# A change to a kernel

A Trainium2 kernel in raw Bass. Each change is traced through the code before it is run; then its result is given, and at the end why.

## The inputs

From the reference program:

~~~python
D_MODEL = 1024
BATCH = 1
SEQ = 512
DEPTH = 2
EPS = 1e-6
A_WIDTH = 256
A_GROUPS = 4
A_GROUP_DIM = A_WIDTH // A_GROUPS
A_CHUNK = 128
MLA_HEADS = 8
Q_LORA = 384
KV_LORA = 256
QK_NOPE = 64
QK_ROPE = 32
V_DIM = 64
QK_DIM = QK_NOPE + QK_ROPE
ROPE_THETA = 10000.0
Q_BLOCK = 128
POOL_WINDOWS = (2, 4, 8, 16)
C_WIDTH = 256
C_GROUP = C_WIDTH // len(POOL_WINDOWS)
N_BRANCH = 3
SPLITS = (A_WIDTH, 2 * A_WIDTH, 2 * A_WIDTH + Q_LORA, 2 * A_WIDTH + Q_LORA + KV_LORA,
          2 * A_WIDTH + Q_LORA + KV_LORA + QK_ROPE,
          2 * A_WIDTH + Q_LORA + KV_LORA + QK_ROPE + C_WIDTH)
IN_COLS = SPLITS[-1] + N_BRANCH * D_MODEL
PEER_HEADS = 8
N_KEYS = 128
N_EXPERTS = N_KEYS * N_KEYS
PEER_DKEY = 256
PEER_HALF = PEER_DKEY // 2
PEER_TOPK = 16
PEER_BLOCK = 128
kernel_name = "hybrid_gated_mixers_peer_trunk"
_drawn_inputs = setup_inputs
def setup_inputs(seed: int = 0) -> dict:
    key = jax.random.key(seed)
    ks = jax.random.split(key, 24)
    f32 = jnp.float32
    nrm = lambda k, shape, s: jax.random.normal(k, shape, f32) * s
    L, D = DEPTH, D_MODEL
    x = nrm(ks[0], (BATCH, SEQ, D), 1.0)
    c = nrm(ks[1], (BATCH, D), 1.0)
    offs = jax.random.randint(ks[2], (BATCH, 1), 0, 4096, dtype=jnp.int32)
    positions = (offs + jnp.arange(SEQ, dtype=jnp.int32)[None, :]).astype(jnp.int32)
    return {
        "x": x,
        "c": c,
        "positions": positions,
        "w_mod": nrm(ks[3], (L, D, 6 * D), 0.5 * D ** -0.5),
        "b_mod": nrm(ks[4], (L, 6 * D), 0.02),
        "w_in": nrm(ks[5], (L, D, IN_COLS), D ** -0.5),
        "w_s": nrm(ks[6], (L, A_GROUPS, A_CHUNK, A_CHUNK), A_CHUNK ** -0.5),
        "b_s": 1.0 + nrm(ks[7], (L, A_GROUPS, A_CHUNK), 0.02),
        "q_norm": 1.0 + nrm(ks[8], (L, Q_LORA), 0.02),
        "w_uq": nrm(ks[9], (L, Q_LORA, MLA_HEADS * QK_DIM), Q_LORA ** -0.5),
        "kv_norm": 1.0 + nrm(ks[10], (L, KV_LORA), 0.02),
        "w_ukv": nrm(ks[11], (L, KV_LORA, MLA_HEADS * (QK_NOPE + V_DIM)), KV_LORA ** -0.5),
        "w_pool": nrm(ks[12], (L, len(POOL_WINDOWS), C_GROUP, C_GROUP), C_GROUP ** -0.5),
        "pool_scale": 1.0 + nrm(ks[13], (L, C_WIDTH), 0.02),
        "w_a": nrm(ks[14], (L, A_WIDTH, D), A_WIDTH ** -0.5),
        "w_b": nrm(ks[15], (L, MLA_HEADS * V_DIM, D), (MLA_HEADS * V_DIM) ** -0.5),
        "w_c": nrm(ks[16], (L, C_WIDTH, D), C_WIDTH ** -0.5),
        "w_o": nrm(ks[17], (L, D, D), D ** -0.5),
        "w_pq": nrm(ks[18], (L, D, PEER_HEADS * PEER_DKEY), D ** -0.5),
        "sub_keys": nrm(ks[19], (L, PEER_HEADS, 2, N_KEYS, PEER_HALF), PEER_HALF ** -0.5),
        "u_tab": nrm(ks[20], (L, N_EXPERTS, D), D ** -0.5),
        "v_tab": nrm(ks[21], (L, N_EXPERTS, D), 0.5),
        "final_norm": 1.0 + nrm(ks[22], (D,), 0.02),
    }
def setup_inputs(seed=0):
    import zlib
    import numpy as np
    out = dict(_drawn_inputs(seed))
    spreads = {}
    factors = {'b_s': 7.287, 'q_norm': 8.0, 'kv_norm': 8.0, 'pool_scale': 6.129, 'final_norm': 2.831}
    for name, (base, spread) in spreads.items():
        noise = np.random.default_rng([zlib.crc32(name.encode()), seed]).standard_normal(out[name].shape)
        drawn = base * np.exp(spread * noise) if base else spread * noise
        out[name] = __import__('jax').numpy.asarray(drawn.astype(out[name].dtype))
    for name, factor in factors.items():
        out[name] = (out[name] * factor).astype(out[name].dtype)
    return out
~~~

## The kernel

This version passes the check below. Parts that the changes do not touch are left out, as marked.

~~~python
from concourse import bass, mybir
from concourse.alu_op_type import AluOpType as ALU
import numpy as np
ACT = mybir.ActivationFunctionType
AX = mybir.AxisListType.X
F32 = mybir.dt.float32
F32R = mybir.dt.float32r
I32 = mybir.dt.int32
U32 = mybir.dt.uint32
BF16 = mybir.dt.bfloat16
ds = bass.ds
P = 128
DEPTH = 2
D = 1024
KC = D // P
S = 512
TT = S // P
EPS = 1e-6
HEADS, NOPE, ROPE, VD = 8, 64, 32, 64
QK = NOPE + ROPE
HALF = ROPE // 2
Q_LORA, KV_LORA = 384, 256
WINDOWS = (2, 4, 8, 16)
SCALE = 1.0 / float(np.sqrt(QK))
NEG = -3.0e38
PH, TOPK, NKEYS = 8, 16, 128
TB = 32
DB = 3
SD = DB * P
NTB = SD // TB
AG = 4
GT = 8
# ... lines 33 to 35 left out
UR, VR = 6, 8
QT = 4
# ... lines 38 to 43 stand in the diff
FLIPPED = (P_KR, P_ZV, P_ZV + 1, P_ZP, P_ZP + 1)
N_FLIP = len(FLIPPED)
T_U = 8
N_T = PH * (2 + T_U)
REST = 8
BLK_U = 4
# ... lines 50 to 55 left out
M_V = M_R2 + REST
M_ALL = M_V + P
# ... lines 58 to 60 left out
N_BANKED = M_V // 2
RAW, RING = 4, 4
LEAD = 2
# ... lines 64 to 101 left out
    for two in ((("ya", 0), ("ya", 1)), (("ya", 2), ("ya", 3)), (("win", 0), ("win", 1)),
                (("pool", 0), ("pool", 1)), (("win", 2), ("win", 3)), (("pool", 2), ("pool", 3))):
# ... lines 104 to 136 left out
assert QUADS_AT + PER_QUAD * QUADS == P
MADE_AT = {}
for q in range(QUADS):
# ... lines 140 to 171 stand in the diff
    top_of = [nc.sbuf_base + -nc.sbuf_base % 32]
    def sb(name, shape, dt=F32, at=None):
        size = (2 if dt == BF16 else 4) * int(np.prod(shape[1:]))
        size += -size % 32
        off = top_of[0] if at is None else at
        if at is None:
            top_of[0] += size
        return nc.alloc_sbuf_tensor_at(name, shape, dt, offset=off)
    x_sb = sb("x_sb", [P, KC, S])
    mov_at = top_of[0]
    mov = sb("mov", [P, 2, KC, S], F32R)
    vrow = sb("vrow", [P, VR, D], at=mov_at)
    raw = sb("raw", [P, RAW, KC, P])
    whl = sb("whl", [P, RING, 2, KC, P], F32R)
    mod = sb("mod_cols", [P, N_MOD])
    bmod = sb("bmod", [P, N_MOD])
    c_act = sb("c_act", [P, D])
    fin = sb("fin", [P, KC])
    ident = sb("ident", [P, P])
    identr = sb("identr", [P, P], F32R)
    lbase = sb("lbase", [P, 1])
    ones = sb("ones", [P, P])
    causal = sb("causal", [P, P])
    ident16 = sb("ident16", [P, P], BF16)
# ... lines 196 to 201 stand in the diff
    pscale = sb("pscale", [P, 2])
    bn6 = sb("bn6", [P, TT, 6])
# ... lines 204 to 211 left out
    sq = sb("sq", [P, 2, S])
    root = sb("root", [P, S])
    free = top_of[0]
# ... lines 215 to 219 left out
    y_at = top_of[0]
    y = sb("y", [P, KC, S])
    ukv = sb("ukv", [P, 2, HEADS * (NOPE + VD)], at=y_at)
    tok = sb("tok", [P, 2, HEADS, QK], at=y_at + 8192)
    lat_at = top_of[0]
    lat = sb("lat", [P, 5, S])
    wsT = sb("wsT", [P, 4, P], at=lat_at)
# ... lines 227 to 230 left out
    uq = sb("uq", [P, 3, HEADS * QK], at=gst_at)
# ... lines 232 to 239 left out
    wpl = sb("wpl", [P, 2, 64])
    ht_at = top_of[0]
    ytmp = sb("ytmp", [P, 2, S])
    ht = sb("ht", [P, 2, S], at=ht_at)
# ... lines 244 to 267 left out
    keys = sb("keys", [P, 2 * PH, P])
# ... lines 269 to 293 left out
    pos_i = sb("pos_i", [P, TT], I32, at=free)
    pos_f = sb("pos_f", [P, TT], at=free + 32)
    frq = sb("frq", [P, HALF], at=free + 64)
    ang = sb("ang", [P, TT, HALF], at=free + 256)
# ... lines 298 to 312 stand in the diff
    c_ready, identr_made = sem("c_ready"), sem("identr_made")
# ... lines 314 to 320 stand in the diff
    ln_var, ln_root, ln_ready = sem("ln_var"), sem("ln_root"), sem("ln_ready")
    proj_ready, tok_act, tok_dve = sem("proj_ready"), sem("tok_act"), sem("tok_dve")
# ... lines 323 to 350 left out
    v_done, x_added = sem("v_done"), sem("x_added")
    out_ready, out_done = sem("out_ready"), sem("out_done")
    dve_step, setup_step = sem("dve_step"), sem("setup_step")
    def raw_n(m):
        return RAW_OF[("m", m)] if m < M_T else N_HEAD + m - M_T
    def wait_raw(eng, l, m, more=0):
        n = raw_n(m)
        eng.wait_ge(raw_in[n % RAW], l * (16 * RAW_USES) + more * (16 // RAW) + 16 * (n // RAW + 1))
    def split_hi(act, l, m, more=0):
        wait_raw(act, l, m, more)
        act.wait_ge(gemm_done, 1 + l * M_ALL + more + max(m - RING + 1, 0))
        nc.scalar.copy(whl[:, m % RING, 0], raw[:, raw_n(m) % RAW]).then_inc(hi_done, 1)
    def banked(m, l, more_half=0):
        return bank_free[m % 2], 1 + l * N_BANKED + more_half + m // 2 + 1
    def split_lo(dve, l, m, more=0):
        dve.wait_ge(hi_done, l * M_ALL + more + m + 1)
        nc.vector.tensor_tensor(whl[:, m % RING, 1], raw[:, raw_n(m) % RAW],
                                whl[:, m % RING, 0].bitcast(F32), ALU.subtract).then_inc(lo_done, 1)
    def gemm(pe, l, m, src=mov, more=0, more_half=0, rows=None, chunks=range(KC), cols=S):
        pe.wait_ge(lo_done, 1 + l * M_ALL + more + m + 1)
        pe.wait_ge(bank_free[m % 2], 1 + l * N_BANKED + more_half + m // 2)
        w = whl[:, m % RING]
        for k in chunks:
            if rows:
                pe.wait_ge(rows[0], rows[1] + k + 1)
            o = ps[:, m % 2, :cols]
            nc.tensor.matmul(o, w[:, 0, k], src[:, 0, k, :cols], start=(k == 0), stop=False)
            nc.tensor.matmul(o, w[:, 0, k], src[:, 1, k, :cols], start=False, stop=False)
# ... lines 379 to 384 stand in the diff
    SQ_H1, SQ_LAT, SQ_H2, SQ_ALL = 0, KC, KC + 5, 2 * KC + 5
    def square(act, l, q, src):
        act.wait_ge(sq_used, 1 + l * SQ_ALL + max(q - 1, 0))
        nc.scalar.activation(sq[:, q % 2], src, ACT.Square).then_inc(sq_ready, 1)
    def sum_squares(pe, l, q, bank, first, last):
        pe.wait_ge(sq_ready, l * SQ_ALL + q + 1)
# ... lines 391 to 396 stand in the diff
    SSQ_BANK = (2, 2, 3, 2)
    def take_root(act, l, k, width):
# ... lines 399 to 408 stand in the diff
    block.__enter__()
    primed = [gemm_done, lo_done, *bank_free, sq_used, flip_used, tok_act, tok_dve, turn_act, turn_dve, side_out,
# ... lines 411 to 413 left out
    def _(sp):
        for signal in primed:
            sp.sem_inc(signal, 1)
        for signal in (gmm_done, stage_ready):
            sp.sem_inc(signal, 1)
        sp.sem_inc(dot_done, UR)
        sp.sem_inc(quad_done, 2)
        def load(l, n, src, freed=None):
            slot = n % RAW
            if freed is None:
                if n < RAW:
                    sp.wait_ge(lo_done, 1 + l * M_ALL)
                else:
                    kind, i = ORDER[n - RAW]
                    if kind == "mod":
                        sp.wait_ge(mod_done, l * N_MODX + i - MOD_FIRST + 1)
                    else:
                        sp.wait_ge(lo_done, 1 + l * M_ALL + i + 1)
            sp.dma_start(raw[:, slot], src).then_inc(raw_in[slot], 16)
# ... lines 433 to 442 stand in the diff
            for n, (kind, i) in enumerate(ORDER):
                if kind == "mod":
                    src = w_mod[ds(l * N_MOD + i, 1)].rearrange("o p (k c) -> p (o k) c", k=KC)
                elif i < M_ABC:
# ... lines 447 to 453 left out
            with sp.Fori(0, PH // 2) as two:
                for n in range(2 * (2 + T_U)):
# ... lines 456 to 458 left out
                    sp.wait_ge(lo_done, 1 + l * M_ALL + two * (2 * (2 + T_U)) + (M_T + n - RAW + 1))
                    load(l, N_HEAD + n, src, freed=True)
            def run(first_m, first_a, times, table):
                settle(sp)
                with sp.Fori(0, times) as i:
                    for j in range(4):
                        sp.wait_ge(lo_done, 1 + l * M_ALL + i * 4 + (first_m + j - RAW + 1))
# ... lines 466 to 468 left out
        for c in range(KC):
            sp.wait_ge(out_ready, c + 1)
            sp.dma_start(out[:, c], x_sb[:, c]).then_inc(out_done, 16)
# ... lines 472 to 482 stand in the diff
        nc.gpsimd.memset(causal[:], 0.0)
        nc.gpsimd.memset(ident[:], 0.0).then_inc(consts_made, 1)
        pool.wait_ge(consts_made, 1)
# ... lines 486 to 489 left out
        nc.gpsimd.iota(iota[:], [[1, P]], base=0, channel_multiplier=0,
                       allow_small_or_imprecise_dtypes=True).then_inc(consts_made, 1)
        pool.wait_ge(consts_made, 2)
        for half in range(2):
# ... lines 494 to 513 stand in the diff
                    pool.wait_ge(mid_in, l * (16 * N_MID) + 16 * N_MID)
                    settle(pool)
                    nc.gpsimd.affine_select(out=wsT[:], in_=wsT[:], compare_op=ALU.is_ge, fill=0.0, base=0,
# ... lines 517 to 526 left out
                settle(pool)
                pool.dma_start(gst[:, j % 6], gate_d[j]).then_inc(gate_in[j % 6], 16)
# ... lines 529 to 535 stand in the diff
                               g_d[n].rearrange("p b x -> p (b x)")).then_inc(gt_in[n % 2], 16)
            def load_h(a):
# ... lines 538 to 586 left out
            pool.wait_ge(gemm_done, 1 + l * M_ALL + M_V)
            pool.wait_ge(idv_ready, l + 1)
            for j in range(P):
# ... lines 590 to 598 left out
                if j == DOTS_V:
                    gather_v(0)
                    gather_v(1)
                    pool.wait_ge(dot_done, UR + l * SLOTS + SLOTS)
# ... lines 603 to 608 stand in the diff
                    load_mod(i + 1)
    @block.tensor
# ... lines 611 to 629 stand in the diff
                    for t in range(TT):
                        mm = nc.tensor.transpose(ps[:, 7, t * P:(t + 1) * P],
                                                 ytmp[:, i % 2, t * P:(t + 1) * P], ident[:])
                    mm.then_inc(flipped, 1)
                elif kind == "ssq":
                    if i == 0:
                        pe.wait_ge(root_ready, l * 4 + 1)
                    sum_squares(pe, l, SQ_LAT + i, 2 if i < 3 else 3, i in (0, 3), i in (2, 4))
                elif kind == "proj":
                    t = i % TT
                    if i == 0:
                        pe.wait_ge(params_in, l * (16 * N_PARAMS) + 16 * N_PARAMS)
# ... lines 642 to 645 left out
                    w, ks, first, width = (uq, 3, 0, HEADS * QK) if i < TT else (ukv, 2, 3, HEADS * (NOPE + VD))
                    for c0 in range(0, width, S):
                        c1 = min(c0 + S, width)
                        for k in range(ks):
                            mm = nc.tensor.matmul(flat[:, c0:c1], lat[:, first + k, t * P:(t + 1) * P],
# ... lines 651 to 717 left out
                elif kind == "pv":
# ... lines 719 to 722 left out
                    for j in range(t + 1):
                        for b in range(2):
                            h = 2 * two + b
                            mm = nc.tensor.matmul(ps[64 * b:64 * b + 64, 6 + two % 2, t * P:(t + 1) * P],
# ... lines 727 to 733 left out
            for i in range(KC):
                m = M_ABC + i
                pe.wait_ge(lo_done, 1 + l * M_ALL + m + 1)
                pe.wait_ge(bank_free[m % 2], 1 + l * N_BANKED + m // 2)
                w = whl[:, m % RING]
                for n, k in enumerate(Y_ORDER):
                    if i == 0:
                        pe.wait_ge(mov_ready, l * 3 * KC + KC + n + 1)
                    b = (0, 0, 1, 1, 1, 1, 2, 2)[k]
                    first, last = k in (0, 2, 6), k in (1, 5, 7)
# ... lines 744 to 746 left out
                    mm = nc.tensor.matmul(o, w[:, 1, k], mov[:, 0, k], start=False, stop=last)
                mm.then_inc(gemm_done, 1)
            for i in range(KC):
                gemm(pe, l, M_WO + i, src=mrg, rows=(merged_lo, l * KC) if i == 0 else None)
# ... lines 751 to 765 stand in the diff
                            pe.wait_ge(keys_in, l * 16 + 16)
                        pe.wait_ge(*banked(m - 2, l, two * (2 + T_U)))
                        pe.wait_ge(score_used, 1 + l * 2 * PH + two * 4 + (2 * h + side))
                        for t in range(TT):
                            mm = nc.tensor.matmul(ps[:, 2 + side, t * P:(t + 1) * P],
# ... lines 771 to 773 left out
                        mm.then_inc(score_ready, 1)
# ... lines 775 to 779 left out
            for c in range(KC):
                o = ps[:, 4 + c // 4, c % 4 * P:(c % 4 + 1) * P]
                nc.tensor.matmul(o, mov[:, 0, c, SD:], identr[:], start=True, stop=False)
                mm = nc.tensor.matmul(o, mov[:, 1, c, SD:], identr[:], start=False, stop=True)
            mm.then_inc(htok_turned, 1)
            for n in range(REST):
                gemm(pe, l, M_R1 + n, cols=SD)
                if n == SEL_AT:
# ... lines 788 to 790 left out
                    for b, src in ((2, sel1), (3, sel2), (4, topv)):
                        for t in range(TT if b < 4 else DB):
                            mm = nc.tensor.transpose(ps[:, b, t * P:(t + 1) * P],
# ... lines 794 to 861 left out
            for c in range(KC):
# ... lines 863 to 865 left out
                bank = c % 4 * 2 + c // 4
# ... lines 867 to 877 stand in the diff
        nc.scalar.copy(ident16[:], ident[:])
        nc.scalar.copy(causal16[:], causal[:])
# ... lines 880 to 905 stand in the diff
                    bank = ps[:, i % 2]
                    act.wait_ge(gemm_done, 1 + l * M_ALL + i + 1)
                    if i < P_KR:
                        square(act, l, SQ_LAT + i, bank)
                        nc.scalar.copy(lat[:, i], bank).then_inc(bank_free[i % 2], 1)
                    elif i in FLIPPED:
# ... lines 912 to 914 left out
                        if P_ZV <= i < P_ZU:
                            ins = nc.scalar.activation(ytmp[:, f % 2], bank, ACT.Gelu_apprx_tanh)
                        else:
                            ins = nc.scalar.copy(ytmp[:, f % 2], bank)
                        ins.then_inc(bank_free[i % 2], 1)
                    elif i < P_ZP:
                        nc.scalar.activation(ug[:, i - P_ZU], bank, ACT.Gelu_apprx_tanh
                                             ).then_inc(bank_free[i % 2], 1)
# ... lines 923 to 968 left out
                elif kind == "y":
# ... lines 970 to 975 left out
                    nc.scalar.copy(mov[:, 0, k], y[:, k]).then_inc(y_hi, 1)
                elif kind == "qk":
# ... lines 978 to 981 left out
                    nc.scalar.activation(pr[:, i % 2, :n], ps[:, 2 + i % 2, :n], ACT.Exp,
                                         bias=nmx[:, i % 2:i % 2 + 1], scale=SCALE,
                                         accum_out=rsum[:, i % 2:i % 2 + 1]).then_inc(exp_ready, 1)
            split_hi(act, l, M_ABC + LEAD)
            for i in range(KC):
                split_hi(act, l, M_ABC + i + 1 + LEAD)
                act.wait_ge(merged, l * KC + i + 1)
# ... lines 989 to 994 stand in the diff
                act.wait_ge(*banked(M_WO + i, l))
                square(act, l, SQ_H2 + i, x_sb[:, i])
            norm_h(l, 1)
            def post_u(a, m):
                act.wait_ge(gemm_done, 1 + l * M_ALL + m + 1)
                act.wait_ge(h_out[a % 2], 16 + l * (8 * P) + 16 * (a // 2))
                nc.scalar.activation(hst[:, a % 2], ps[:, m % 2, :SD], ACT.Gelu_apprx_tanh
                                     ).then_inc(bank_free[m % 2], 1)
# ... lines 1003 to 1035 left out
            for e in range(N_G):
# ... lines 1037 to 1044 left out
                bank, at = 4 + 2 * (e % 2), e % BLK_U * GT
# ... lines 1046 to 1066 left out
            for half in range(2):
                for t in (2, 0):
                    if (half, t) == (1, 0):
                        act.wait_ge(gemm_done, 1 + l * M_ALL + M_ALL)
# ... lines 1071 to 1092 stand in the diff
        setup.link(last)
        magic, tau = 12582912.0, 2 * np.pi
# ... lines 1095 to 1101 left out
        setup.link(nc.vector.tensor_scalar(over[:], ang[:], float(np.pi / 2), None, ALU.add))
        setup.link(nc.vector.tensor_scalar(turns[:], over[:], below, -tau, ALU.is_gt, ALU.mult))
# ... lines 1104 to 1120 stand in the diff
                    dve.wait_ge(t_hi, l * 2 * KC + n + 1)
# ... lines 1122 to 1134 stand in the diff
                    for a in (0, 1) if i == 0 else (i + 1,):
                        if a < N_MODX:
                            n = RAW_OF[("mod", MOD_FIRST + a)]
# ... lines 1138 to 1149 left out
                elif kind == "flip" and i == 2:
                    dve.wait_ge(flip_used, 1 + l * N_FLIP + 3)
                    settle(dve)
                    for t in range(TT):
                        last = nc.vector.bn_stats(bn6[:, t], vg[:, t])
                    chain.link(last)
                    settle(dve)
                    for t in range(TT):
                        last = nc.vector.bn_aggr(bn2[:, t], bn6[:, t])
# ... lines 1159 to 1444 left out
            for j in range(P):
# ... lines 1446 to 1472 left out
                if j in MOD_AT:
                    i = MOD_AT[j]
# ... lines 1475 to 1480 stand in the diff
                dve.wait_ge(quad_done, 2 + l * QUADS + QUADS)
                nc.vector.tensor_copy(otok[:, DB, half * S:(half + 1) * S], ps[:, 6 + half]).then_inc(otok_dve, 1)
            chain.link(nc.vector.tensor_scalar(lbase[:], lbase[:], float(N_EXP), None, ALU.add))
            for c in range(KC):
                dve.wait_ge(otok_turned, l * KC + c + 1)
# ... lines 1486 to 1499 stand in the diff
    freq = (1.0 / (10000.0 ** (np.arange(0, ROPE, 2, dtype=np.float32) / ROPE))).astype(np.float32)
    s, t = np.arange(P)[:, None], np.arange(P)[None, :]
# ... lines 1502 to 1508 left out
def _panels(w):
    l, r, c = w.shape
    return np.ascontiguousarray(w.reshape(l, r // P, P, c // P, P).transpose(0, 3, 2, 1, 4)).reshape(l * (c // P), P, r)
def _columns(v):
    return np.ascontiguousarray(np.swapaxes(v.reshape(v.shape[:-1] + (v.shape[-1] // P, P)), -1, -2))
# ... lines 1514 to 1516 left out
def kernel(**inputs):
# ... lines 1518 to 1520 left out
    L = DEPTH
    freq, band = _constants()
    w = a["w_in"]
    at = np.cumsum([0, 256, 256, Q_LORA, KV_LORA, ROPE, 256, 3 * D])
    zu, zv, cq, ckv, kr, zp, zg = (w[:, :, at[i]:at[i + 1]] for i in range(7))
    zg = zg.reshape(L, D, 3, KC, P).transpose(0, 1, 3, 2, 4).reshape(L, D, 3 * D)
    w_in = np.concatenate([cq, ckv, kr, np.zeros((L, D, P - ROPE), w.dtype), zv, zu, zp, zg], axis=2)
# ... lines 1528 to 1538 stand in the diff
        "b_s": a["b_s"].reshape(L, -1),
        "qkv_gain": np.concatenate([_columns(a["q_norm"]), _columns(a["kv_norm"])], axis=2),
        "w_uq": _rows(a["w_uq"]),
# ... lines 1542 to 1551 left out
        "fin_gain": _columns(a["final_norm"]),
    }
    nc = bacc.Bacc("TRN2", target_bir_lowering=False, num_devices=1)
# ... lines 1555 to 1561 stand in the diff
~~~

## The check

Each version is built for the chip and then run in the instruction-level simulator with its race detector on. The run must end, and the outputs must be finite and agree with the reference within bounds. A version can fail by a data race, a semaphore race, a deadlock, NaN or inf, wrong values, a read of memory that it has not written, or a refusal by the build. The simulator fills memory that was never written with NaN and refuses most reads of bytes that still belong to an earlier tile.

## Change 1, to the kernel above

~~~diff
--- before.py
+++ after.py
@@ -38,6 +38,7 @@
 QUADS = P // QT
 N_MOD = 6 * KC
 MOD_FIRST = 2 * KC
+MOD0 = 8
 N_MODX = N_MOD - MOD_FIRST
 N_IN = 36
 P_KR, P_ZV, P_ZU, P_ZP, P_GATE = 5, 6, 8, 10, 12
@@ -140,32 +141,19 @@
     MADE_AT[30 + q if q < 2 else QUADS_AT + 2 * PER_QUAD * (q // 2) + 1 + q % 2] = q
 GATHER_AT = {QUADS_AT + 2 * PER_QUAD * (q // 2) + q % 2: q for q in range(2, QUADS)}
 MOD_AT = {30 + 6 * i: i for i in range(MOD_FIRST)}
+BIAS_AT = P - 16
 Y_ORDER = (0, 1, 6, 7, 2, 3, 4, 5)
 STEPS = mixer_steps()
 HALVED = {i for kind, i in STEPS if kind == "half"}
 class Chain:
-    def __init__(self, eng, sem, per_layer):
-        self.eng, self.sem, self.per_layer = eng, sem, per_layer
-        self.layer, self.base, self.n = 0, 0, 0
-    def start(self, layer):
-        self.layer, self.base, self.n = layer * self.per_layer, 0, 0
-    def mark(self, ins):
+    def __init__(self, eng, sem):
+        self.eng, self.sem, self.n = eng, sem, 0
+    def link(self, ins):
         ins.then_inc(self.sem, 1)
         self.n += 1
-    def wait(self):
-        self.eng.wait_ge(self.sem, self.layer + self.base + self.n)
-    def link(self, ins):
-        self.mark(ins)
-        self.wait()
-    def enter(self, i, count):
-        self.outer, self.inner, self.count = self.base, self.n, count
-        self.base, self.n = i * count + (self.base + self.n), 0
-    def leave(self, times):
-        assert self.n == self.count, (self.n, self.count)
-        self.base, self.n = self.outer, self.inner + times * self.count
-DVE_CHAIN = 266
-def build_trunk(nc, xT, c, pos, freq, bands, w_mod, b_mod, w_in, w_sT, b_s, qkv_gain, w_uq, w_ukv,
-                w_pool, pool_scale, w_abc, w_o, w_pq, keysT, uT_tab, u_rows, v_tab, fin_gain, out, dve_chain):
+        self.eng.wait_ge(self.sem, self.n)
+def build_trunk(nc, xT, c, cT, pos, freq, bands, w_mod, w_mod0, b_mod, w_in, w_sT, b_s, qkv_gain, w_uq, w_ukv,
+                w_pool, pool_scale, w_abc, w_o, w_pq, keysT, uT_tab, u_rows, v_tab, fin_gain, out):
     gate_d = nc.dram_tensor("gate_spill", [3 * KC, P, S], F32, kind="Internal").ap()
     h_d = nc.dram_tensor("expert_spill", [P, P, SD], F32, kind="Internal").ap()
     g_d = nc.dram_tensor("weight_spill", [P // AG, P, NTB, AG * TB], F32, kind="Internal").ap()
@@ -196,6 +184,11 @@
     causal16 = sb("causal16", [P, P], BF16)
     iota = sb("iota", [P, P])
     eps = sb("eps", [P, 1])
+    warm = sb("warm", [P, 1])
+    rt4 = sb("rt4", [P, TT])
+    rinv4 = sb("rinv4", [P, TT])
+    c8 = sb("c8", [P, KC])
+    sig8 = sb("sig8", [P, KC])
     cos = sb("cos", [P, TT, HALF])
     sin = sb("sin", [P, TT, HALF])
     gain = sb("gain", [P, 5])
@@ -298,15 +291,16 @@
     turns = sb("turns", [P, TT, HALF], at=free + 512)
     over = sb("over", [P, TT, HALF], at=free + 768)
     c_sig = sb("c_sig", [P, D], at=free + 2048)
-    mod0 = sb("mod0", [P, 4, D], at=free + 4 * D + 2048)
-    assert free + 4 * D + 2048 + 16 * D <= lat_at
+    mod0 = sb("mod0", [P, MOD0, KC, P], at=free + 4 * D + 2048)
+    assert free + 4 * D + 2048 + 4 * MOD0 * D <= y_at
     modv = sb("modv", [P, D], at=htok_at)
     ps = nc.alloc_psum_tensor("ps", [P, 8, S], F32)
     sem = nc.alloc_semaphore
     raw_in = [sem(f"raw_in{i}") for i in range(RAW)]
     hi_done, lo_done, gemm_done = sem("hi_done"), sem("lo_done"), sem("gemm_done")
     mod_done, mod0_done, modv_done, modv_in = sem("mod_done"), sem("mod0_done"), sem("modv_done"), sem("modv_in")
-    mod0_in = [sem(f"mod0_in{i}") for i in range(4)]
+    mod0_in = [sem(f"mod0_in{i}") for i in range(MOD0)]
+    c8_in, c8_ready = sem("c8_in"), sem("c8_ready")
     bank_free = [sem("bank0_free"), sem("bank1_free")]
     c_in, x_in = sem("c_in"), sem("x_in")
     start_in, consts_made, rope_made = sem("start_in"), sem("consts_made"), sem("rope_made")
@@ -314,7 +308,7 @@
     bias_in, params_in, mid_in, keys_in = sem("bias_in"), sem("params_in"), sem("mid_in"), sem("keys_in")
     ws_masked = sem("ws_masked")
     sq_ready, sq_used = sem("sq_ready"), sem("sq_used")
-    root_ready, rstd_ready = sem("root_ready"), sem("rstd_ready")
+    root_ready, rstd_ready, root_spread = sem("root_ready"), sem("rstd_ready"), sem("root_spread")
     t_ready, t_hi, mov_ready = sem("t_ready"), sem("t_hi"), sem("mov_ready")
     lat_norm = sem("lat_norm")
     flipped, flip_used = sem("flipped"), sem("flip_used")
@@ -379,6 +373,19 @@
             mm = nc.tensor.matmul(o, w[:, 1, k], src[:, 0, k, :cols], start=False, stop=(k == KC - 1))
         if chunks[-1] == KC - 1:
             mm.then_inc(gemm_done, 1)
+    def gemm_two(pe, l, m, rows, more=0, more_half=0):
+        for j in range(2):
+            pe.wait_ge(lo_done, 1 + l * M_ALL + more + m + j + 1)
+            pe.wait_ge(bank_free[(m + j) % 2], 1 + l * N_BANKED + more_half + (m + j) // 2)
+        for k in range(KC):
+            pe.wait_ge(rows[0], rows[1] + k + 1)
+            for j in range(2):
+                w, o = whl[:, (m + j) % RING], ps[:, (m + j) % 2]
+                nc.tensor.matmul(o, w[:, 0, k], mov[:, 0, k], start=(k == 0), stop=False)
+                nc.tensor.matmul(o, w[:, 0, k], mov[:, 1, k], start=False, stop=False)
+                mm = nc.tensor.matmul(o, w[:, 1, k], mov[:, 0, k], start=False, stop=(k == KC - 1))
+                if k == KC - 1:
+                    mm.then_inc(gemm_done, 1)
     def mod_column(column, panel, signal):
         nc.vector.tensor_tensor_reduce(panel, panel, c_act[:], 1.0, 0.0, ALU.mult, ALU.add, column
                                        ).then_inc(signal, 1)
@@ -391,6 +398,26 @@
         mm = nc.tensor.matmul(ps[:, bank], ones[:], sq[:, q % 2], start=first, stop=last)
         mm.then_inc(sq_used, 1)
         return mm
+    def token_squares(pe, tile, bank, first, last):
+        for t in range(TT):
+            mm = nc.tensor.matmul(ps[:, bank, t:t + 1], tile[:, t * P:(t + 1) * P], ones[:, 0:1], start=first and t == 0,
+                                  stop=last and t == TT - 1)
+        return mm
+    def spread_root(pe, bank, n, count):
+        pe.wait_ge(rstd_ready, n)
+        for t in range(TT):
+            mm = nc.tensor.matmul(ps[:, bank, t * P:(t + 1) * P], rinv4[:, t:t + 1].to_broadcast([P, P]), ident[:],
+                                  start=True, stop=True)
+        mm.then_inc(root_spread, 1)
+    def first_squares(pe, l):
+        for q in range(KC):
+            if q == 0:
+                pe.wait_ge(x_added, l * KC + 3)
+            pe.wait_ge(sq_ready, l * SQ_ALL + SQ_H1 + q + 1)
+            token_squares(pe, sq[:, q % 2], 2, q == 0, q == KC - 1).then_inc(sq_used, 1)
+    def rstd4(dve, l, k):
+        dve.wait_ge(root_ready, l * 4 + k + 1)
+        nc.vector.reciprocal(rinv4[:], rt4[:]).then_inc(rstd_ready, 1)
     def rstd(dve, l, k):
         dve.wait_ge(root_ready, l * 4 + k + 1)
         nc.vector.reciprocal(root[:], root[:]).then_inc(rstd_ready, 1)
@@ -399,10 +426,14 @@
         act.wait_ge(sq_used, 1 + l * SQ_ALL + (SQ_H1 + KC, SQ_LAT + 3, SQ_LAT + 5, SQ_ALL)[k])
         if k == 2:
             act.wait_ge(lat_norm, l * 5 + 3)
-        elif k:
-            act.wait_ge(mov_ready, l * (3 * KC) + (KC, None, 2 * KC)[k - 1])
-        nc.scalar.activation(root[:], ps[:, SSQ_BANK[k]], ACT.Sqrt, bias=eps[:], scale=1.0 / width
-                             ).then_inc(root_ready, 1)
+        if k in (0, 3):
+            nc.scalar.activation(rt4[:], ps[:, SSQ_BANK[k], :TT], ACT.Sqrt, bias=eps[:], scale=1.0 / width
+                                 ).then_inc(root_ready, 1)
+        else:
+            nc.scalar.activation(root[:], ps[:, SSQ_BANK[k]], ACT.Sqrt, bias=eps[:], scale=1.0 / width
+                                 ).then_inc(root_ready, 1)
+    def warm_root(act):
+        nc.scalar.activation(warm[:], eps[:], ACT.Sqrt)
     def settle(eng):
         eng.nop(nofuse=True)
     block = nc.Block()
@@ -433,10 +464,11 @@
         def panel(table, at):
             return table[ds(at, 1)].rearrange("o p (k c) -> p (o k) c", k=KC)
         for i in range(MOD_FIRST):
-            if i >= 4:
-                sp.wait_ge(mod0_done, i - 3)
-            sp.dma_start(mod0[:, i % 4], w_mod[i]).then_inc(mod0_in[i % 4], 16)
-            if i == 3:
+            if i >= MOD0:
+                sp.wait_ge(mod0_done, i - MOD0 + 1)
+            sp.dma_start(mod0[:, i % MOD0].rearrange("p k c -> p (k c)"), w_mod0[i % 2 * KC + i // 2]
+                         ).then_inc(mod0_in[i % MOD0], 16)
+            if i == MOD0 - 1:
                 sp.wait_ge(x_in, 16)
                 sp.sem_inc(x_added, KC)
         with sp.Fori(0, DEPTH) as l:
@@ -472,11 +504,14 @@
         sp.wait_ge(out_done, 16 * KC)
     @block.gpsimd
     def _(pool):
+        one = lambda t, l: t[ds(l, 1)].rearrange("o p n -> p (o n)")
+        pool.dma_start(c8[:], cT).then_inc(c8_in, 16)
+        pool.dma_start(x_sb[:], xT).then_inc(x_in, 16)
+        pool.dma_start(bmod[:], one(b_mod, 0)).then_inc(bias_in, 16)
         pool.dma_start(c_act[:], c.to_broadcast([P, D])).then_inc(c_in, 16)
         pool.dma_start(pos_i[:], pos).then_inc(start_in, 16)
         pool.dma_start(frq[:], freq).then_inc(start_in, 16)
         pool.dma_start(fin[:], fin_gain).then_inc(start_in, 16)
-        pool.dma_start(x_sb[:], xT).then_inc(x_in, 16)
         nc.gpsimd.memset(ones[:], 1.0)
         nc.gpsimd.memset(eps[:], EPS)
         nc.gpsimd.memset(lbase[:], 0.0)
@@ -494,20 +529,18 @@
             pool.dma_start(g_d[half, 0:1, 0, :16], ones[0:1, :16]).then_inc(stage_out[half], 16)
         for l in range(DEPTH):
             pool.wait_ge(rope_made, 1)
-            one = lambda t: t[ds(l, 1)].rearrange("o p n -> p (o n)")
-            pool.dma_start(bmod[:], one(b_mod)).then_inc(bias_in, 16)
-            pool.dma_start(gain[:], one(qkv_gain)).then_inc(params_in, 16)
-            pool.dma_start(pscale[:], one(pool_scale)).then_inc(params_in, 16)
-            pool.dma_start(wpl[:].rearrange("p a b -> p (a b)"), one(w_pool)).then_inc(params_in, 16)
+            pool.dma_start(gain[:], one(qkv_gain, l)).then_inc(params_in, 16)
+            pool.dma_start(pscale[:], one(pool_scale, l)).then_inc(params_in, 16)
+            pool.dma_start(wpl[:].rearrange("p a b -> p (a b)"), one(w_pool, l)).then_inc(params_in, 16)
             pool.wait_ge(mov_ready, l * (3 * KC) + 2)
             settle(pool)
-            pool.dma_start(uq[:].rearrange("p a b -> p (a b)"), one(w_uq)).then_inc(params_in, 16)
-            pool.dma_start(ukv[:].rearrange("p a b -> p (a b)"), one(w_ukv)).then_inc(params_in, 16)
+            pool.dma_start(uq[:].rearrange("p a b -> p (a b)"), one(w_uq, l)).then_inc(params_in, 16)
+            pool.dma_start(ukv[:].rearrange("p a b -> p (a b)"), one(w_ukv, l)).then_inc(params_in, 16)
             for j in range(3 * KC):
                 if j == 0:
                     pool.wait_ge(proj_ready, l * 2 * TT + 2 * TT)
                     settle(pool)
-                    pool.dma_start(wsT[:].rearrange("p a b -> p (a b)"), one(w_sT)).then_inc(mid_in, 16)
+                    pool.dma_start(wsT[:].rearrange("p a b -> p (a b)"), one(w_sT, l)).then_inc(mid_in, 16)
                     pool.dma_start(bsb[:].rearrange("p a b -> p (a b)"),
                                    b_s[ds(l, 1)].to_broadcast([P, 4 * P])).then_inc(mid_in, 16)
                     pool.dma_start(band[:], bands).then_inc(mid_in, 16)
@@ -529,7 +562,7 @@
             pool.wait_ge(merged, l * KC + KC)
             pool.wait_ge(gemm_done, 1 + l * M_ALL + M_T)
             settle(pool)
-            pool.dma_start(keys[:].rearrange("p a b -> p (a b)"), one(keysT)).then_inc(keys_in, 16)
+            pool.dma_start(keys[:].rearrange("p a b -> p (a b)"), one(keysT, l)).then_inc(keys_in, 16)
             def load_g(n):
                 settle(pool)
                 pool.dma_start(gt[:, n % 2].rearrange("p b a t -> p (b a t)"),
@@ -603,6 +636,8 @@
                     load_mod(0)
                 if j in GATHER_AT:
                     gather_v(GATHER_AT[j])
+                if j == BIAS_AT and l + 1 < DEPTH:
+                    pool.dma_start(bmod[:], one(b_mod, l + 1)).then_inc(bias_in, 16)
                 if j - 1 in MOD_AT and MOD_AT[j - 1] + 1 < MOD_FIRST:
                     i = MOD_AT[j - 1]
                     pool.wait_ge(modv_done, l * MOD_FIRST + i + 1)
@@ -611,19 +646,27 @@
     def _(pe):
         pe.wait_ge(consts_made, 2)
         pe.wait_ge(identr_made, 1)
+        pe.wait_ge(c8_ready, 2)
+        for i in range(MOD_FIRST):
+            if i == MOD0:
+                first_squares(pe, 0)
+            if i == MOD0 + 2:
+                spread_root(pe, 2, 1, 1)
+            pe.wait_ge(mod0_in[i % MOD0], 16 * (i // MOD0 + 1))
+            for k in range(KC):
+                mm = nc.tensor.matmul(ps[:, 7, i:i + 1], mod0[:, i % MOD0, k], c8[:, k:k + 1],
+                                      start=(k == 0), stop=(k == KC - 1))
+            mm.then_inc(mod0_done, 1)
         with pe.Fori(0, DEPTH) as l:
-            for q in range(KC):
-                if q == 0:
-                    pe.wait_ge(x_added, l * KC + 3)
-                sum_squares(pe, l, SQ_H1 + q, 2, q == 0, q == KC - 1)
-            pe.wait_ge(x_added, l * KC + KC)
             for kind, i in STEPS:
                 if kind == "half":
                     gemm(pe, l, i, chunks=range(KC // 2))
                 elif kind == "panel" and i in HALVED:
                     gemm(pe, l, i, chunks=range(KC // 2, KC))
-                elif kind == "panel":
-                    gemm(pe, l, i, rows=(mov_ready, l * 3 * KC) if i == 0 else None)
+                elif kind == "panel" and i == 0:
+                    gemm_two(pe, l, 0, (mov_ready, l * 3 * KC))
+                elif kind == "panel" and i != 1:
+                    gemm(pe, l, i)
                 elif kind == "flip":
                     pe.wait_ge(*banked(FLIPPED[i], l))
                     pe.wait_ge(flip_used, 1 + l * N_FLIP + i)
@@ -751,15 +794,20 @@
                 if i == 1:
                     pe.wait_ge(merged, l * KC + KC)
             pe.wait_ge(sq_used, 1 + l * SQ_ALL + SQ_H2 + KC - 1)
-            nc.tensor.matmul(ps[:, 2], ones[:], root[:], start=True, stop=False)
-            sum_squares(pe, l, SQ_H2 + KC - 1, 2, False, True)
+            token_squares(pe, root, 2, True, False)
+            pe.wait_ge(sq_ready, l * SQ_ALL + SQ_ALL)
+            token_squares(pe, sq[:, (SQ_ALL - 1) % 2], 2, False, True).then_inc(sq_used, 1)
+            spread_root(pe, 2, l * 4 + 4, l * 2 + 2)
             settle(pe)
             with pe.Fori(0, PH // 2) as two:
                 for n in range(2 * (2 + T_U)):
                     h, j = divmod(n, 2 + T_U)
                     m = M_T + n
-                    gemm(pe, l, m, more=two * (2 * (2 + T_U)), more_half=two * (2 + T_U),
-                         rows=None if n else (mov_ready, l * 3 * KC + 2 * KC), cols=S if j < 2 else SD)
+                    if n == 0:
+                        gemm_two(pe, l, m, (mov_ready, l * 3 * KC + 2 * KC), more=two * (2 * (2 + T_U)),
+                                 more_half=two * (2 + T_U))
+                    elif n > 1:
+                        gemm(pe, l, m, more=two * (2 * (2 + T_U)), more_half=two * (2 + T_U), cols=S if j < 2 else SD)
                     if j in (2, 3):
                         side = j - 2
                         if n == 2:
@@ -867,11 +915,13 @@
                 for t in range(TT):
                     mm = nc.tensor.transpose(ps[:, bank, t * P:(t + 1) * P], otok[:, t, c * P:(c + 1) * P], ident[:])
                 mm.then_inc(otok_turned, 1)
-        pe.wait_ge(x_added, DEPTH * KC + 3)
-        for q in range(KC):
-            sum_squares(pe, DEPTH, q, 2, q == 0, q == KC - 1)
+            first_squares(pe, l + 1)
+            pe.wait_ge(x_added, l * KC + 2 * KC)
+            spread_root(pe, 2, l * 4 + 5, l * 2 + 3)
     @block.scalar
     def _(act):
+        act.wait_ge(c8_in, 16)
+        nc.scalar.activation(sig8[:], c8[:], ACT.Sigmoid).then_inc(c8_ready, 1)
         act.wait_ge(c_in, 16)
         nc.scalar.activation(c_sig[:], c_act[:], ACT.Sigmoid).then_inc(c_ready, 1)
         act.wait_ge(consts_made, 2)
@@ -880,26 +930,30 @@
         nc.scalar.copy(identr[:], ident[:]).then_inc(identr_made, 1)
         for half in range(2):
             act.dma_start(h_d[half, 0:1, :16], ones[0:1, :16]).then_inc(h_out[half], 16)
-        act.wait_ge(rope_made, 1)
-        nc.scalar.activation(sin[:], ang[:], ACT.Sin)
-        nc.scalar.activation(cos[:], over[:], ACT.Sin).then_inc(rope_made, 1)
         def norm_h(l, which):
             if not which:
+                warm_root(act)
+                if l:
+                    split_hi(act, l, 0)
                 for q in range(KC):
                     act.wait_ge(x_added, l * KC + q + 1)
                     square(act, l, SQ_H1 + q, x_sb[:, q])
             take_root(act, l, 3 * which, D)
-            if not which:
-                for m in range(LEAD):
-                    split_hi(act, l, m)
+            if l and not which:
+                split_hi(act, l, 1)
             sh = (0, 3 * KC)[which]
             for c in range(KC):
                 act.wait_ge(t_ready, l * 2 * KC + which * KC + c + 1)
                 nc.scalar.activation(mov[:, 0, c], ht[:, c % 2], ACT.Identity, bias=mod[:, sh + c:sh + c + 1]
                                      ).then_inc(t_hi, 1)
+                if not (l or which) and c >= KC - 3 and c < KC - 1:
+                    split_hi(act, l, c - (KC - 3))
         for l in range(DEPTH):
-            act.wait_ge(consts_made, 2)
             norm_h(l, 0)
+            if l == 0:
+                act.wait_ge(rope_made, 1)
+                nc.scalar.activation(sin[:], ang[:], ACT.Sin)
+                nc.scalar.activation(cos[:], over[:], ACT.Sin).then_inc(rope_made, 1)
             for kind, i in STEPS:
                 if kind == "panel":
                     split_hi(act, l, i + LEAD)
@@ -989,6 +1043,7 @@
                 if i == 0:
                     act.wait_ge(pv_ready, l * 16 + 16)
                 nc.scalar.copy(mrg[:, 0, i], ytmp[:, i % 2]).then_inc(merged_hi, 1)
+            warm_root(act)
             for i in range(KC):
                 if i:
                     split_hi(act, l, M_WO + i + LEAD)
@@ -1071,22 +1126,21 @@
                     else:
                         act.wait_ge(v_done, l * (2 * DB - 1) + half * DB + (3, None, 2)[t])
                     nc.scalar.copy(otok[:, t, half * S:(half + 1) * S], ps[:, 2 * t + half]).then_inc(otok_act, 1)
+        warm_root(act)
         for q in range(KC):
             act.wait_ge(x_added, DEPTH * KC + q + 1)
             square(act, DEPTH, q, x_sb[:, q])
         take_root(act, DEPTH, 0, D)
     @block.vector
     def _(dve):
-        chain = Chain(dve, dve_step, dve_chain)
+        chain = Chain(dve, dve_step)
+        dve.wait_ge(c8_ready, 1)
+        nc.vector.tensor_tensor(c8[:], c8[:], sig8[:], ALU.mult).then_inc(c8_ready, 1)
         dve.wait_ge(c_ready, 1)
         nc.vector.tensor_tensor(c_act[:], c_act[:], c_sig[:], ALU.mult).then_inc(c_ready, 1)
         dve.wait_ge(c_ready, 2)
-        def first_columns(start, stop):
-            for i in range(start, stop):
-                dve.wait_ge(mod0_in[i % 4], 16 * (i // 4 + 1))
-                mod_column(mod[:, i:i + 1], mod0[:, i % 4], mod0_done)
         dve.wait_ge(start_in, 16 * N_START)
-        setup = Chain(dve, setup_step, 0)
+        setup = Chain(dve, setup_step)
         setup.link(nc.vector.tensor_copy(pos_f[:], pos_i[:]))
         for t in range(TT):
             last = nc.vector.tensor_scalar(ang[:, t], frq[:], pos_f[:, t:t + 1], None, ALU.mult)
@@ -1104,17 +1158,23 @@
         setup.link(nc.vector.tensor_tensor(over[:], over[:], turns[:], ALU.add))
         setup.link(nc.vector.tensor_scalar(over[:], over[:], below, -below, ALU.min, ALU.max))
         nc.vector.tensor_scalar(ang[:], ang[:], below, -below, ALU.min, ALU.max).then_inc(rope_made, 1)
-        first_columns(0, MOD_FIRST)
-        dve.wait_ge(mod0_done, MOD_FIRST)
+        dve.wait_ge(bias_in, 16)
         def norm_h(l, which):
-            rstd(dve, l, 3 * which)
-            dve.wait_ge(rstd_ready, l * 4 + 3 * which + 1)
+            if l and not which:
+                split_lo(dve, l, 0)
+            rstd4(dve, l, 3 * which)
+            dve.wait_ge(root_spread, l * 2 + which + 1)
             sh, sc = (0, 3 * KC)[which], (KC, 4 * KC)[which]
             for c in range(KC + 1):
+                if c < KC and not (l or which):
+                    dve.wait_ge(mod0_done, 2 * c + 2)
+                    nc.vector.tensor_tensor(mod[:, c:c + 1], ps[:, 7, 2 * c:2 * c + 1], bmod[:, c:c + 1], ALU.add)
+                    chain.link(nc.vector.scalar_tensor_tensor(mod[:, KC + c:KC + c + 1], ps[:, 7, 2 * c + 1:2 * c + 2], 1.0,
+                                                              bmod[:, KC + c:KC + c + 1], ALU.add, ALU.add))
                 if c < KC:
                     if c >= 2:
                         dve.wait_ge(mov_ready, l * 3 * KC + (0, 2 * KC)[which] + c - 1)
-                    nc.vector.scalar_tensor_tensor(ht[:, c % 2], x_sb[:, c], mod[:, sc + c:sc + c + 1], root[:],
+                    nc.vector.scalar_tensor_tensor(ht[:, c % 2], x_sb[:, c], mod[:, sc + c:sc + c + 1], ps[:, 2],
                                                    ALU.mult, ALU.mult).then_inc(t_ready, 1)
                 if c:
                     n = which * KC + c - 1
@@ -1122,13 +1182,11 @@
                     nc.vector.scalar_tensor_tensor(mov[:, 1, c - 1], ht[:, (c - 1) % 2],
                                                    mod[:, sh + c - 1:sh + c], mov[:, 0, c - 1].bitcast(F32),
                                                    ALU.add, ALU.subtract).then_inc(mov_ready, 1)
-                if not which and c in (1, KC):
-                    split_lo(dve, l, c // KC)
+                if not (l or which) and c >= KC - 1:
+                    split_lo(dve, l, c - (KC - 1))
+                if l and not which and c == 1:
+                    split_lo(dve, l, 1)
         for l in range(DEPTH):
-            chain.start(l)
-            dve.wait_ge(bias_in, l * 16 + 16)
-            chain.link(nc.vector.tensor_tensor(mod[:, :MOD_FIRST], mod[:, :MOD_FIRST], bmod[:, :MOD_FIRST], ALU.add))
-            chain.link(nc.vector.tensor_scalar(mod[:, KC:2 * KC], mod[:, KC:2 * KC], 1.0, None, ALU.add))
             norm_h(l, 0)
             for kind, i in STEPS:
                 if kind == "panel":
@@ -1475,6 +1533,12 @@
                     dve.wait_ge(modv_in, l * (16 * MOD_FIRST) + 16 * (i + 1))
                     settle(dve)
                     mod_column(mod[:, i:i + 1], modv[:], modv_done)
+                if j == P - 2 and l + 1 < DEPTH:
+                    dve.wait_ge(bias_in, (l + 2) * 16)
+                    dve.wait_ge(modv_done, (l + 1) * MOD_FIRST)
+                    chain.link(nc.vector.tensor_tensor(mod[:, :MOD_FIRST], mod[:, :MOD_FIRST], bmod[:, :MOD_FIRST],
+                                                       ALU.add))
+                    chain.link(nc.vector.tensor_scalar(mod[:, KC:2 * KC], mod[:, KC:2 * KC], 1.0, None, ALU.add))
             for half in range(2):
                 dve.wait_ge(v_done, l * (2 * DB - 1) + half * DB + 1)
                 nc.vector.tensor_copy(otok[:, 1, half * S:(half + 1) * S], ps[:, 2 + half]).then_inc(otok_dve, 1)
@@ -1486,14 +1550,10 @@
                 bank = c % 4 * 2 + c // 4
                 nc.vector.scalar_tensor_tensor(x_sb[:, c], ps[:, bank], mod[:, 5 * KC + c:5 * KC + c + 1], x_sb[:, c],
                                                ALU.mult, ALU.add).then_inc(x_added, 1)
-            if dve_chain:
-                assert chain.n == dve_chain, chain.n
-            else:
-                print("dve chain", chain.n)
-        rstd(dve, DEPTH, 0)
-        dve.wait_ge(rstd_ready, DEPTH * 4 + 1)
+        rstd4(dve, DEPTH, 0)
+        dve.wait_ge(root_spread, DEPTH * 2 + 1)
         for c in range(KC):
-            nc.vector.scalar_tensor_tensor(x_sb[:, c], x_sb[:, c], fin[:, c:c + 1], root[:], ALU.mult, ALU.mult
+            nc.vector.scalar_tensor_tensor(x_sb[:, c], x_sb[:, c], fin[:, c:c + 1], ps[:, 2], ALU.mult, ALU.mult
                                            ).then_inc(out_ready, 1)
     block.__exit__(None, None, None)
 def _constants():
@@ -1528,11 +1588,13 @@
     host = {
         "xT": np.ascontiguousarray(a["x"][0].T.reshape(KC, P, S).transpose(1, 0, 2)),
         "c": a["c"],
+        "cT": _columns(a["c"])[0],
         "pos": np.ascontiguousarray(a["positions"][0].reshape(TT, P).T),
         "freq": freq,
         "bands": band,
         "w_mod": np.concatenate([a["w_mod"].transpose(0, 2, 1).reshape(L * N_MOD, P, D),
                                  np.zeros((MOD_FIRST, P, D), w.dtype)]),
+        "w_mod0": _panels(a["w_mod"][:1, :, :MOD_FIRST * P]),
         "b_mod": _columns(a["b_mod"]),
         "w_in": _panels(w_in),
         "w_sT": np.ascontiguousarray(a["w_s"].transpose(0, 3, 1, 2)).reshape(L, P, -1),
@@ -1555,7 +1617,7 @@
     args = {k: nc.dram_tensor(f"in_{k}", v.shape, mybir.dt.from_np(v.dtype), kind="ExternalInput").ap()
             for k, v in host.items()}
     args["out"] = nc.dram_tensor("out_x", (P, KC, S), F32, kind="ExternalOutput").ap()
-    build_trunk(nc, dve_chain=DVE_CHAIN, **args)
+    build_trunk(nc, **args)
     r = run_bass_kernel_spmd(nc, [{f"in_{k}": v for k, v in host.items()}], core_ids=[0])
     got = r.results[0]["out_x"]
     return np.ascontiguousarray(got.transpose(1, 0, 2).reshape(D, S).T)[None]
~~~

### Trace

1. Hunks in order.
 - `MOD0 = 8` and `BIAS_AT = P - 16` are added. `Chain` loses `start`, `mark`, `wait`, `enter`, `leave`.
 - Inputs `cT` and `w_mod0` are added. Small tiles `warm`, `rt4`, `rinv4`, `c8`, `sig8` are added. `mod0` grows to 8 slots of 4096 B.
 - New semaphores are `c8_in`, `c8_ready`, `root_spread`, and four more `mod0_in`, eight in all.
 - PE helpers added: `gemm_two` (banks 0, 1), `token_squares` (bank 2, columns 0 to 3), `spread_root` (bank 2), `first_squares`. `rstd4` is added and `take_root` writes `rt4` for k 0 and 3.
 - SP loads `w_mod0`. Pool reorders its loads and moves the next `bmod` load to j = 112.
 - PE computes the first 16 modulation columns into bank 7. ACT and DVE reorder `norm_h`. DVE reads bank 7 and bank 2.
 - The tail uses `rinv4` and bank 2. The host builds `cT` and `w_mod0`.

2. Does the removal of `Chain` methods break a caller? The printed DVE code uses `link` only, and `chain.start(l)` is removed. DVE runs a Python `for l`, so the cumulative `self.n` is right. The middle of the DVE program is left out, so other callers cannot be read there.

3. Space. The new small tiles add 5 × 32 = 160 B. `mod0` now ends at free + 6144 + 32768 = free + 38912, asserted to be ≤ `y_at`. The lines that set `y_at` are partly left out, so the total cannot be formed. Staying below `y_at` keeps `mod0` clear of `ukv` at `y_at` and `uq` further up, which Pool loads after `mov_ready` 2.

4. Modulation values. SP loads `w_mod0[i % 2 * KC + i // 2]`: i = 0 takes panel 0, i = 1 panel 8, i = 15 panel 15. `_panels` gives `[p, k*128+m] = w[k*128+p, panel*128+m]`, and `_columns(c)[0]` gives `c8[p, k] = c[k*128+p]`. The product over k is the wanted column. DVE reads column 2c as shift and 2c+1 as scale, adding 1.0 and bias. These match.

5. Slots and start-up order. Load i = 8 waits `mod0_done` ≥ 1; load 15 waits 8, and PE reaches 8 before `first_squares`. PE waits `mod0_in[i % 8]` at 16 or 32. `c8_ready` goes to 1 (ACT sigmoid), then 2 (DVE multiply), and PE waits 2. SP raises `x_added` after load 7, so PE at i = 8 can proceed. ACT squares q = 0, 1 on the primed `sq_used`, and q = 2 waits 2, which PE gives. No cycle.

6. Root counts. `rstd_ready` rises 4 per layer: PE's waits are 1, then l*4+4, l*4+5, so 1, 4, 5, 8, 9. `root_spread` increments serve waits 1, 2, 3, 4, 5, the last being `DEPTH * 2 + 1`. `rt4` is overwritten only after DVE has read it, by way of the spread. `root` is no longer read by `norm_h`, so dropping the `mov_ready` wait for k = 1 leaves no reader there.

7. Are the column sums right when only t = 0 carries `start`? The Trainium skill's PSUM page says that a first matmul clears the bits of the whole bank and that a write on a clear bit overwrites. For q = 0, t = 1 to 3 overwrite; for q ≥ 1 all four accumulate. For the second norm, `root` opens the group and `sq[:, 20 % 2]` closes it. The spread gives out[m, n] = rinv4[n, t], correct along tokens. Each DVE use has one PSUM tensor input, `ps[:, 2]`, which is legal.

8. Is bank 2 free when squares start in layer 1? The transpose for c = 1 used bank 2 (`c % 4 * 2 + c // 4`), and `first_squares(pe, l + 1)` waits for three additions of the layer. c = 1 is among them. After the spread, PE's next bank-2 write follows `gemm_two`, which waits eight `mov_ready`, hence all DVE reads of `ps[:, 2]`. Closed.

9. `gemm_two` needs weights m and m+1. In layer 0 ACT splits 0 and 1 after c = 5 and 6; DVE splits low parts at c = 7 and 8 without waiting on PE's `gemm_two`. In layer 1 `split_hi(act, 1, 0)` waits `gemm_done` ≥ 1 + `M_ALL`, satisfied by layer 0. For M_T, `M_WO + 7 + LEAD` supplies the second panel's high part; the matching DVE low split is left out. Both banks are waited for. In the second trip of `two`, gemm n = 1 needs the drain of n = 19, and the PE work that ACT's `post_u` needs for it is already issued. No deadlock shows.

10. ACT now reads `ang` and `over` after `norm_h(0, 0)`. They lie below `mod0`, at free + 256 and free + 768. `hi_done` for panel 2 comes after the Sin reads, so steps that depend on that panel follow them. `warm_root` reads `eps`, whose memset precedes the `consts_made` wait of 2.

11. Bias for layer 1: Pool loads at j = 112; DVE at j = 126 waits `bias_in` 32 and `modv_done` 16, the last column being at j = 120. The link increments order the reads in the next norm.

12. Bank 7 in the prologue. PE executes, with `if i == MOD0 + 2: spread_root(pe, 2, 1, 1)`, the spread before i = 10, then `nc.tensor.matmul(ps[:, 7, i:i + 1], ...)` for i = 10 to 15. DVE passes `dve.wait_ge(root_spread, 1)` right after that spread. At c = 0 it waits `mod0_done` ≥ 2, already at 10, and reads `ps[:, 7, 0:1]` and `ps[:, 7, 1:2]`. Does anything hold PE's i = 10 until that read ends, or the read until i = 15?

13. PE's only waits from i = 10 on are `mod0_in[i % MOD0]`, which SP's loads satisfy. SP waits `mod0_done`, raised by PE, never a DVE signal. DVE's waits for c = 0 to 4 ask for 2, 4, 6, 8, 10, all met before PE writes column 10. At c = 5 the wait is 12, while columns 12 to 15 may still be in progress; at c = 6 it is 14. Only c = 7, with 16, is after the last write.

14. The columns differ, so no byte is stale. The bank is the same, on all four quadrants. The Trainium skill's PSUM page says that a TensorE write with a VectorE read on one bank and quadrant collides even at disjoint columns, and asks for semaphores by bank. The removed block `first_columns` kept these columns in SBUF, and its `dve.wait_ge(mod0_done, MOD_FIRST)` went with it. This pair is unordered.

15. Are the later uses of bank 7 similar? The flip transposes come after `gemm_two`, which needs eight `mov_ready`, so all DVE reads precede them. The exposure is limited to the layer 0 prologue.

16. Values, counts and buffer reuse close where they are printed. The single fault found is the bank 7 overlap from step 12: no wait separates PE writes of columns 10 to 15 from DVE reads of lower columns, on every schedule. It is met early, before the first panel. If the race check works by bytes only, the version would pass; if by bank, it fails there. The forecast is a PSUM bank conflict, with that uncertainty kept.

Verdict before the run: it fails with a data race (chance of passing: 45 in 100).

### Result

The version failed with a data race.

~~~text
PsumBankConflict: PSUM bank conflict (core 0): DVE READ(ps) and the earlier PE WRITE(ps) both use PSUM bank 7, partitions 0-31, and nothing orders them: the earlier instruction is PE instruction #126 and engine DVE is only synchronized with PE instructions through #116.
Prior Instruction I-5324 :  PE Matmult out=[dt.float32@ps_set+3595:[[4096, 128], [1, 1]]] in=[dt.float32@c8_70_set+1:[[8, 128], [1, 1]], dt.float32@mod0_156_set+3200:[[8192, 128], [1, 128]]] start_tensor_calc=False stop_tensor_calc=False tile_size=(128, 128) tile_position=(0, 0) 
Current Instruction I-17609 : DVE TensorTensor wait:S[mod0_done]>=2 out=[dt.float32@mod_cols_54_set:[[48, 128], [1, 1]]] in=[dt.float32@ps_set+3584:[[4096, 128], [1, 1]], dt.float32@bmod_55_set:[[48, 128], [1, 1]]] op=AluOpType.add 
  Fil
~~~

## Trying a fix

Steps 12 to 14 found this fault. DVE's `TensorTensor` reads `ps_set+3584`, bank 7 column 0, after `mod0_done>=2`; PE #126 writes 3595, column 11, and DVE is ordered only through #116. A repair must put all sixteen columns before DVE's first bank 7 read.

~~~diff
--- before.py
+++ after.py
@@ -1168,5 +1168,5 @@
             for c in range(KC + 1):
                 if c < KC and not (l or which):
-                    dve.wait_ge(mod0_done, 2 * c + 2)
+                    dve.wait_ge(mod0_done, MOD_FIRST)
                     nc.vector.tensor_tensor(mod[:, c:c + 1], ps[:, 7, 2 * c:2 * c + 1], bmod[:, c:c + 1], ALU.add)
                     chain.link(nc.vector.scalar_tensor_tensor(mod[:, KC + c:KC + c + 1], ps[:, 7, 2 * c + 1:2 * c + 2], 1.0,
~~~

PE raises `mod0_done` once per column, so 16 places every prologue write to bank 7 before the first DVE read. PE needs only `rstd_ready` 1 from DVE before column 10, and DVE gives that earlier, so no cycle forms. The next bank 7 writes follow eight `mov_ready`. No count or space changes. The remaining risk is a second fault in the reordered norms or in left-out lines, which the early stop hid. Chance of passing: 77 in 100.

The patched version passed the check.

The run confirms that waiting for 16 orders the prologue's bank 7 use; the patched version was not run on a chip. The patch cures the fault and keeps the columns on PE, but gives up the overlap of DVE's first reads with columns 10 to 15. The forecast's "PE needs only `rstd_ready` 1 from DVE before column 10" is false: PE also waits for `c8_ready` 2, whose second increment DVE makes. The sentence that a repair "must" put all sixteen columns first is too strict: waits that hold each later PE write to bank 7 until DVE's earlier reads of it have ended, and each read until the writes issued before it have ended, would also order the bank.

## Why change 1 failed

The rule that decides is on the Trainium skill's PSUM page: guard by bank and quadrant, not by address. Before the change, `first_columns` formed these columns on DVE from `mod0` in SBUF, so PE and DVE shared no PSUM bank for them. By the PSUM page a chip is harmed too: a write overlapping a read raises `PSUM_COLLISION` and mostly corrupts the read (not run).

The trace in hindsight. The forecast before the first run was right. Steps 12 to 14 decided it, and they hold.

The result settles step 16's doubt: the check works by bank, since the pair it names uses different columns. Steps 2, 3 and 9 rested partly on left-out lines: other `Chain` callers, the place of `uq`, and the matching low split for the second M_T panel. The pass of the patched version, which keeps those parts, meets these doubts as far as the simulator goes.

To carry over. When a change brings two of PE, ACT and DVE to one PSUM bank, check the order by bank and quadrant rather than by column: for each pair of accesses by different engines, a wait must put one wholly before the other. A wait for the columns being read does not order the read against the columns still to be written.
